# A change to a kernel

A Trainium2 kernel in raw Bass. Each change is traced through the code before it is run; then its result is given, and at the end why.

## The inputs

From the reference program:

~~~python
D_MODEL = 1024
BATCH = 1
SEQ = 512
DEPTH = 2
D_CONV = D_MODEL
CONV_WIDTH = 3
RET_HEADS = 4
RET_QK_DIM = 128
RET_V_DIM = 256
RET_QK = RET_HEADS * RET_QK_DIM
RET_V = RET_HEADS * RET_V_DIM
CHUNK = 128
ROPE_BASE = 10000.0
D_FF = 4 * D_MODEL
EPS = 1e-6
MAX_START = 1024
IN_SIZES = (D_CONV, D_CONV, D_CONV, RET_QK, RET_QK, RET_V, RET_V, D_MODEL, D_MODEL)
D_IN = 3 * D_CONV + 2 * RET_QK + 2 * RET_V + 2 * D_MODEL
DEPTH_2 = 1
GRID_W = 64
CTX_LEN = 256
N_MIXERS = 2
N_MOD = 6
NORM_EPS = 1e-6
NA_HEADS = 16
NA_HEAD_DIM = D_MODEL // NA_HEADS
NA_WIN_H = 8
NA_WIN_W = 16
HY_FILTER_WIDTH = 64
HY_EMB_DIM = 33
HY_BANDS = (HY_EMB_DIM - 1) // 2
HY_SHORT_WIDTH = 3
HY_DECAY_TARGET = 1e-2
HY_SHORT_DECAY_PCT = 0.3
HY_LONG_DECAY_PCT = 1.5
D_FF_2 = 2816
FFN_CONV_WIDTH = 3
_drawn_inputs = setup_inputs
def setup_inputs(seed=0):
    out = dict(first_inputs(seed))
    for name, value in second_inputs(seed + 1).items():
        if name != "x":
            out[name + "_2"] = value
    return out
def setup_inputs(seed=0):
    import zlib
    import numpy as np
    out = dict(_drawn_inputs(seed))
    spreads = {}
    factors = {'ret_norm': 6.576,
     'norm_final': 2.727,
     'l0_norm1_2': 7.842,
     'l0_na_q_gain_2': 8.0,
     'l0_na_k_gain_2': 8.0,
     'l0_na_rpb_2': 8.0,
     'l0_ffn_conv_b_2': 31.567,
     'l0_norm2_2': 8.0}
    for name, (base, spread) in spreads.items():
        noise = np.random.default_rng([zlib.crc32(name.encode()), seed]).standard_normal(out[name].shape)
        drawn = base * np.exp(spread * noise) if base else spread * noise
        out[name] = __import__('jax').numpy.asarray(drawn.astype(out[name].dtype))
    for name, factor in factors.items():
        out[name] = (out[name] * factor).astype(out[name].dtype)
    return out
~~~

## The kernel

This version passes the check below. Parts that the changes do not touch are left out, as marked.

~~~python
from contextlib import ExitStack
import numpy as np
import concourse.bass as bass
from concourse import mybir
F32 = mybir.dt.float32
F32R = mybir.dt.float32r
I32 = mybir.dt.int32
ACT = mybir.ActivationFunctionType
ALU = mybir.AluOpType
AX_X = mybir.AxisListType.X
P = 128
D = 1024
DT = D // P
S = 512
DEPTH = 2
# ... lines 16 to 18 left out
LOW_COLS = 2 * P
# ... lines 20 to 22 left out
FF = 4 * D
FF_GROUPS = FF // D
V_WIDE = 512
# ... lines 26 to 40 left out
JOB_FF = JOB_O + O_JOBS
FF_GROUP_JOBS = 2 * DT
LAYER_JOBS = JOB_FF + FF_GROUPS * FF_GROUP_JOBS
# ... lines 44 to 50 left out
TILE_FF = TILE_H2 + DT
LAYER_TILES = TILE_FF + FF_GROUPS * DT
# ... lines 53 to 58 left out
MOD_GROUP = MOD_LAYER // FF_GROUPS
MOD_CTX = 2 * DT // FF_GROUPS
MOD_REST = MOD_GROUP - MOD_CTX
MOD_ORDER = [t for g in range(FF_GROUPS) for t in
             [g * MOD_CTX + s for s in range(MOD_CTX)] + [2 * DT + g * MOD_REST + s for s in range(MOD_REST)]]
MOD_ORDER += range(2 * DT + FF_GROUPS * MOD_REST, MOD_TILES)
CTX = 256
GRID_W, GRID_H = 64, S // 64
NH, HD = 16, 64
WIN = 16
# ... lines 69 to 79 left out
HEAD_KEYS = S + CTX
# ... lines 81 to 90 left out
FAST = ((0, 1), (0, 2), (0, 3), (1, 1), (1, 2))
FAST_JOBS = {L * LAYER_JOBS + JOB_FF + g * FF_GROUP_JOBS + 2 * j: (L, g, j)
             for L, g in FAST for j in range(DT // 2)}
PAIR_OF = {n: i for i, n in enumerate(sorted(FAST_JOBS))}
HALF_T = S // 2
HALF_K = DT // 2
T1, T2, T3, T4 = range(4)
PIECES = ("A11", "S3", "S2", "S4", "A12", "S1", "A22")
PLACE = {"A11": 0, "S3": 1, "S2": 2, "S4": 3, "A12": 4, "S1": 6, "A22": 7}
# ... lines 100 to 139 left out
def build(nc, x, ctx_in, weights, mod_weights, params, positions, decay, key_mask, rpb, block_ones, ident, out):
# ... lines 141 to 144 left out
    with ctx:
        sem = lambda name: ctx.enter_context(nc.semaphore(name))
        KB = 1024
        base = -(-nc.sbuf_base // 64) * 64
        def at(name, offset, shape, dt=F32):
# ... lines 150 to 155 left out
        A_hi, A_lo, Af, Alf = pair("A", 48 * KB)
# ... lines 157 to 174 left out
        root_of = lambda h: Alf[:, RH + h, :]
# ... lines 176 to 179 left out
        set_hi = at("set_hi", 160 * KB, [2 * RING, V_WIDE], F32R)
        set_lo = at("set_lo", 176 * KB, [2 * RING, V_WIDE], F32R)
        set_lo_f = at("set_lo_f", 176 * KB, [2 * RING, V_WIDE])
# ... lines 183 to 236 left out
        stat = at("stat", 204 * KB + 4 * PARAMS + 512 + 8 * MOD_TILES + 256, [12])
        MIN, SUM, INV, IDLE = 0, 2, 4, 6
        CTX_BANK, SUM_BANK, SCORE_BANKS, TURN_BANK, OUT_BANK = 2, 3, (4, 5), 6, 7
        ps = ctx.enter_context(nc.psum_tensor("ps", [P, 8, 512], F32))
        NORM_BANK, MOD_BANK, TOKEN_BANK = 4, 5, 6
        mod_turns = ps[:, MOD_BANK:MOD_BANK + 3, :].rearrange("p b (s n) -> p (b s) n", n=P)
        RET_BANKS, VAR_BANK = (4, 5, 1), 0
        O_BANKS = (2, 6)
# ... lines 245 to 250 stand in the diff
        w_lo_ready = sem("w_lo_ready")
        jobs_done = sem("jobs_done")
        bank_free = sem("bank_free")
        tiles_ready = sem("tiles_ready")
        ev_ready = sem("ev_ready")
        ss_ready = sem("ss_ready")
        ms_ready = sem("ms_ready")
        rt_ready = sem("rt_ready")
# ... lines 259 to 306 left out
        mod_reduced = sem("mod_reduced")
# ... lines 308 to 336 left out
        piece_summed = {piece: sem(f"{piece}_summed") for piece in ("S1", "S2", "S3", "S4")}
        piece_high = {piece: sem(f"{piece}_high") for piece in PIECES if piece != "A22"}
        piece_low = {piece: sem(f"{piece}_low") for piece in PIECES if piece != "A22"}
        piece_used = {piece: sem(f"{piece}_used") for piece in PIECES if piece != "S4"}
        first_copied = sem("first_copied")
        second_kept = sem("second_kept")
        third_kept = sem("third_kept")
        c22_added = sem("c22_added")
        c21_added = sem("c21_added")
        diff_ready = sem("diff_ready")
        diff_scaled = sem("diff_scaled")
        t_whole = sem("t_whole")
# ... lines 349 to 354 stand in the diff
        def vector(which, m=0, who=0):
            if who:
                return mod_ctx[:, (which * DT + m) * 2:(which * DT + m) * 2 + 1]
            at_tile = MOD_ORDER.index(which * DT + m)
            return mod[:, at_tile * 2:at_tile * 2 + 1]
        def all_of(which, who=0):
            if who:
                return mod_ctx[:, 2 * which * DT:2 * (which + 1) * DT].rearrange(
# ... lines 363 to 366 left out
            first = MOD_ORDER.index(which * DT)
            return mod[:, 2 * first:2 * (first + DT)].rearrange("p (g s w) -> p g s w", s=MOD_CTX, w=2)[:, :, :, 0]
        def by_tile(ap, first, count, offset=0):
            return ap[:, offset + 2 * first:offset + 2 * (first + count)].rearrange("p (s w) -> p s w", w=2)[:, :, 0]
# ... lines 371 to 382 left out
        def job_of(T, kind):
            return ATT_JOB + 3 * T + ("k", "q", "v").index(kind)
        def ctx_values(T):
            return ps[:, CTX_BANK, CTX:2 * CTX] if T else ps[:, OUT_BANK, 0:CTX]
        def ctx_sums(T):
            return ps[:, CTX_BANK, CTX:2 * CTX] if T else ps[:, SUM_BANK, 0:CTX]
        def place(piece, pair):
            return PLACE[piece] + (2 * (pair % 2) if piece == "S4" else 0)
# ... lines 391 to 396 stand in the diff
            j, i = FAST_JOBS[n][2], PAIR_OF[n]
            if j == 0:
                engine.wait_ge(jobs_done, n + place(piece, i) // 2 + 1)
            elif piece == "S4":
                engine.wait_ge(jobs_done, n + 2)
            else:
                engine.wait_ge(piece_used[piece], i)
        def head_bias(head, kind):
# ... lines 405 to 410 left out
        def _(sp):
# ... lines 412 to 421 left out
            def load_rounds(first, last):
                with sp.Fori(first, last) as i:
# ... lines 424 to 426 left out
            def load(n):
                before = n - RING
                if before - before % 2 in PAIR_OF:
                    if before % 2 == 0:
                        sp.wait_ge(w_lo_ready, before + 2)
                        sp.wait_ge(piece_summed["S1"], PAIR_OF[before] + 1)
# ... lines 433 to 437 left out
            for L, g in FAST:
# ... lines 439 to 471 left out
        def _(pool):
            def low(n, q, hi=None, lo=None, first=False):
                if hi is None:
                    hi, lo = w_hi[:, q, :], w_lo[:, q, :]
                pool.wait_ge(w_hi_ready, n + 1)
                for c in range(V_WIDE if first else 0, BLK, LOW_COLS):
                    last = nc.gpsimd.tensor_tensor(lo[:, c:c + LOW_COLS], w_raw[:, q, c:c + LOW_COLS],
                                                   hi[:, c:c + LOW_COLS].bitcast(F32), ALU.subtract)
                last.then_inc(w_lo_ready, 1)
            def low_rounds(first, last):
                with pool.Fori(first, last) as i:
                    for q in range(RING):
                        low(i * RING + q, q)
            def piece_lows(piece, n):
                i = PAIR_OF[n]
                s = place(piece, i)
                whole = raw_of(piece, n) if piece[0] == "A" else set_lo_f[:, s, :]
                if piece == "S2":
                    pool.wait_ge(piece_summed["S4"], i + 1)
                if piece == "A22":
                    pool.wait_ge(w_hi_ready, n + 2)
                else:
                    pool.wait_ge(piece_high[piece], i + 1)
                for c in range(0, V_WIDE, LOW_COLS):
                    last = nc.gpsimd.tensor_tensor(set_lo[:, s, c:c + LOW_COLS], whole[:, c:c + LOW_COLS],
                                                   set_hi[:, s, c:c + LOW_COLS].bitcast(F32), ALU.subtract)
                if piece == "A22":
# ... lines 499 to 504 stand in the diff
                core = L * LAYER_JOBS + JOB_G + EARLY_G + RING - 1
                low_rounds(L * LAYER_JOBS // RING + (L == 0), core // RING)
                for n in range(core // RING * RING, core):
                    low(n, n % RING)
                for h in range(RH):
                    pool.wait_ge(o_copied, L * RH + (h + 1))
                    nc.gpsimd.tensor_tensor(Alf[:, h, :], Alf[:, h, :], Alf[:, RH + h, :],
                                            ALU.add).then_inc(squares_added, 1)
# ... lines 513 to 515 left out
                for g in range(FF_GROUPS):
                    n = L * LAYER_JOBS + JOB_FF + g * FF_GROUP_JOBS
                    if (L, g) not in FAST:
                        continue
                    low_rounds(done, n // RING)
                    for piece in ("A11", "S2", "A12", "S4", "A22"):
                        piece_lows(piece, n)
                    for j in range(DT // 2):
                        m = n + 2 * j
                        if j + 1 < DT // 2:
# ... lines 526 to 534 stand in the diff
                if head < 2:
                    pool.wait_ge(bias_cleared, 1)
                pool.wait_ge(toep_loaded[head % 2], (head // 2 + 1) * 16)
                if head >= BIAS_SLOTS:
                    T, a = divmod(head - BIAS_SLOTS, 2)
                    pool.wait_ge(min_ready, 2 * STEPS * T + 2 * (STEPS - 1) + a + 1)
                for kind in range(3):
                    n = REAL_KEYS[kind]
                    o = (head % BIAS_SLOTS) * BIAS_LEN + kind * KEYS + REAL[kind].start
                    t = TOEPLITZ_OFF[kind]
                    last = nc.gpsimd.tensor_tensor(
                        bias[:, o:o + n], mask_sb[:, MASK_OFF[kind]:MASK_OFF[kind] + n],
                        toeplitz[:, head % 2, t:t + n], ALU.subtract)
# ... lines 548 to 565 left out
        def _(pe):
# ... lines 567 to 571 left out
            def job(n, q, hi, lo, tiles, kt=DT, bank=None):
                pe.wait_ge(w_lo_ready, n + 1)
                pe.wait_ge(bank_free, n + 1)
                for k in range(kt):
                    if tiles is not None:
                        pe.wait_ge(tiles_ready, tiles + (k + 1))
                    mm = product(ps[:, q if bank is None else bank, :], (w_hi[:, q, k * P:(k + 1) * P], w_lo[:, q, k * P:(k + 1) * P]),
                                 (hi[:, k, :], lo[:, k, :]), k == 0, k == kt - 1)
                mm.then_inc(jobs_done, 1)
            def jobs(n0, count, hi, lo, tiles, kt=DT):
                with pe.Fori(0, count // RING) as i:
                    for q in range(RING):
                        job(n0 + i * RING + q, q, hi, lo, tiles, kt)
            def quarter(piece, n, dst, B, start=False):
                i = PAIR_OF[n]
                s = place(piece, i)
# ... lines 588 to 591 left out
                for k in range(HALF_K):
                    cols = slice(k * P, (k + 1) * P)
                    mm = product(dst, (set_hi[:, s, cols], set_lo[:, s, cols]), B(k), start and k == 0, k == HALF_K - 1, True)
                if piece == "S4":
# ... lines 596 to 598 left out
            def fast_pair(n, part):
                i, q = PAIR_OF[n], n % RING
# ... lines 601 to 609 left out
                elif part == 7:
                    quarter("S3", n, c21, T(T3), start=True)
                elif part == 6:
                    pe.wait_ge(first_copied, i + 1)
                    quarter("S2", n, c12, T(T2))
                elif part == 2:
                    pe.wait_ge(first_copied, i + 1)
                    quarter("A12", n, c11, B21)
                elif part == 5:
                    pe.wait_ge(second_kept, i + 1)
                    quarter("S1", n, c12, T(T1))
                elif part == 4:
                    pe.wait_ge(third_kept, i + 1)
                    quarter("A22", n, c21, T(T4))
                else:
                    pe.wait_ge(c22_added, i + 1)
                    quarter("S4", n, c12, B22)
            def norm_sum(v, by_token=False):
                pe.wait_ge(ss_ready, v + 1)
                if by_token:
                    if v:
                        pe.wait_ge(mod_reduced, v // 2 * FF_GROUPS)
# ... lines 632 to 640 left out
            def first_products():
                pe.wait_ge(h_high, 1)
                pe.wait_ge(first_split, 1)
                for t in range(TOK):
                    nc.tensor.matmul(ps[:, t, :], H_hi[:, 0, t * P:(t + 1) * P], w_hi[:, 0, 0:V_WIDE],
                                     start=True, stop=False)
                pe.wait_ge(tiles_ready, 1)
                for t in range(TOK):
                    nc.tensor.matmul(ps[:, t, :], H_lo[:, 0, t * P:(t + 1) * P], w_hi[:, 0, 0:V_WIDE],
                                     start=False, stop=False)
                pe.wait_ge(first_low, 1)
# ... lines 652 to 665 stand in the diff
                    mm.then_inc(jobs_done, 1)
            def value_jobs(L, n0, tiles):
                pe.wait_ge(bank_free, n0 + RING)
                for i in range(V_JOBS // RING):
                    if i == 1:
                        pe.wait_ge(rt_ready, 2 * L + 1)
                        if L:
                            pe.wait_ge(mod_read, L)
                    for q in range(RING):
# ... lines 675 to 679 left out
                        elif halves:
# ... lines 681 to 683 left out
                        for kk in range(1 if halves and q == 0 else 0, V_TILES):
# ... lines 685 to 687 left out
                            pe.wait_ge(tiles_ready, tiles + (k + 1))
# ... lines 689 to 694 left out
            def attention(L, n):
# ... lines 696 to 698 left out
                def scores(u):
                    h, j = divmod(u, TOK)
                    if j == 0:
                        pe.wait_ge(tiles_ready, L * LAYER_TILES + TILE_QK + 2 * (h + 1))
# ... lines 703 to 705 left out
                    product(ps[:, RET_BANKS[u % 3], 0:S - j * P], (A_hi[:, RH + h, k_tile], A_lo[:, RH + h, k_tile]),
                            (A_hi[:, h, j * P:S], A_lo[:, h, j * P:S]), True, True).then_inc(sc_ready, 1)
# ... lines 708 to 720 left out
                def variance(h):
# ... lines 722 to 724 left out
                    nc.tensor.matmul(ps[:, VAR_BANK, :], ones[:, :], Alf[:, h, :], start=True,
# ... lines 726 to 748 left out
            for L in range(DEPTH):
# ... lines 750 to 764 left out
                            job(n + JOB_MIX + i * RING + q, q, H_hi, H_lo, tiles + TILE_H)
                        else:
                            job(n + JOB_MIX + i * RING + q, q, B_hi, B_lo, tiles + TILE_BZ)
                jobs(n + JOB_O, O_JOBS, A_hi, A_lo, tiles + TILE_MIX)
                for g in range(FF_GROUPS):
                    hi, lo = (C_hi, C_lo) if (L, g) == (DEPTH - 1, FF_GROUPS - 1) else (A_hi, A_lo)
                    ng = n + JOB_FF + g * FF_GROUP_JOBS
                    ready = tiles + TILE_FF + g * DT
# ... lines 773 to 782 stand in the diff
                            fast_pair(m, 6)
                            if j:
                                fast_pair(m - 2, 3)
                            fast_pair(m, 5 if j == DT // 2 - 1 else 2)
# ... lines 787 to 796 stand in the diff
                            job(ng + DT + m, m % RING, hi, lo, None)
                    elif g == 0:
                        job(ng, 0, H_hi, H_lo, tiles + TILE_H2)
                        norm_sum(2 * L + 1)
                        for m in range(1, DT):
                            job(ng + m, m % RING, H_hi, H_lo, tiles + TILE_H2)
                    elif L == DEPTH - 1 and g == FF_GROUPS - 1:
                        for m in range(DT):
                            job(ng + m, m % RING, H_hi, H_lo, tiles + TILE_H2)
# ... lines 806 to 809 left out
                    else:
                        jobs(ng, DT, H_hi, H_lo, tiles + TILE_H2)
                    if (L, g) not in FAST:
                        jobs(ng + DT, DT, hi, lo, ready)
                    pe.wait_ge(mod_summed, L * FF_GROUPS + g + 1)
                    if L == 0 and g == 0:
                        pe.wait_ge(ident_loaded, 16)
                    pe.wait_ge(mod_reduced, L * FF_GROUPS + g)
# ... lines 818 to 827 left out
            def dense(T, kind, first, last):
                n = job_of(T, kind)
                if first == 0:
# ... lines 831 to 837 left out
                for k in range(first, last):
                    if T == 0 and kind == "k":
                        pe.wait_ge(tiles_ready, ATT_TILE + (k + 1))
# ... lines 841 to 844 left out
            def dense_ctx(T, kind):
# ... lines 846 to 853 left out
                elif T:
# ... lines 855 to 861 left out
            def head_sums(T, kind):
# ... lines 863 to 866 left out
                elif kind == "k":
# ... lines 868 to 888 left out
            def scores(g):
# ... lines 890 to 896 left out
                first = (T % 2) * HEAD_KEYS + KEY0[i]
                for a, (l, r) in enumerate(((0, 0), (0, 1), (1, 0))):
                    for head in range(2):
                        rows = slice(HD * head, HD * head + HD)
                        mm = nc.tensor.matmul(
                            ps[:, SCORE_BANKS[head], :], (q_hi, q_lo)[l][rows, T % 2, i * P:(i + 1) * P],
                            (k_hi, k_lo)[r][rows, first:first + 2 * step].rearrange("p (a n) -> p a n", n=step)[:, :, 0:KEYS],
# ... lines 904 to 932 left out
            def output(m, first, last):
                if first == 0:
# ... lines 935 to 941 left out
                for k in range(first, last):
                    pe.wait_ge(o_split, k + 1)
                    mm = product(ps[:, m, :], weight_tiles(WO_JOB + m, k), (B_hi[:, k, :], A_lo[:, k, :]),
# ... lines 945 to 947 left out
            def output_ahead(first, last):
                if first == 0:
                    pe.wait_ge(w_lo_ready, WO_JOB + WO_AHEAD + 1)
                    pe.wait_ge(min_ready, 2 * STEPS * TILES)
                for k in range(first, last):
                    pe.wait_ge(o_split, k + 1)
                    mm = product(ps[:, WO_BANK, :], (wo_hi[:, k * P:(k + 1) * P], wo_lo[:, k * P:(k + 1) * P]),
                                 (B_hi[:, k, :], A_lo[:, k, :]), k == 0, k == DT - 1)
# ... lines 956 to 964 left out
            def pair_job(n, q0, ready, counted, hi, lo):
                pe.wait_ge(w_lo_ready, n + q0 + 2)
                pe.wait_ge(bank_free, n + q0 + 2)
                for k in range(DT):
                    pe.wait_ge(ready, counted + k + 1)
                    for q in range(q0, q0 + 2):
                        mm = product(ps[:, q, :], weight_tiles(n + q, k), (hi[:, k, :], lo[:, k, :]),
# ... lines 972 to 990 left out
            pe.wait_ge(mod_reduced, DEPTH * FF_GROUPS)
# ... lines 992 to 1090 left out
            for k in range(DT):
                mm = product(ps[:, 1, :], (w5_hi[:, k * P:(k + 1) * P], w5_lo[:, k * P:(k + 1) * P]),
                             (B_hi[:, k, :], A_lo[:, k, :]), k == 0, k == DT - 1)
            mm.then_inc(jobs_done, 1)
            for m in range(WO_AHEAD + 2, DT):
                job(WO_JOB + m, m % RING, B_hi, A_lo, None)
            n, tile = FF2_ROUND * RING, ATT_TILE + 2 * DT
            for g, kt in enumerate(FF2_GROUPS):
                hi, lo = ((A_hi, A_lo), (B_hi, B_lo))[g % 2]
                if g == 0:
# ... lines 1101 to 1103 left out
                    pair_job(n, 2, tiles_ready, ATT_TILE + DT, H_hi, H_lo)
# ... lines 1105 to 1107 left out
                jobs(n + 2 * kt, DT, hi, lo, tile, kt)
# ... lines 1109 to 1111 left out
        def _(act):
# ... lines 1113 to 1168 left out
                    ahead(r, q)
            def piece_highs(piece, n):
                i = PAIR_OF[n]
                s = place(piece, i)
                if piece[0] == "A":
                    block = n + (piece[1] == "2")
                    act.wait_ge(w_loaded[block % RING], (block // RING + 1) * 16)
                    free_of(act, piece, n)
# ... lines 1177 to 1183 stand in the diff
                else:
                    high.then_inc(piece_high[piece], 1)
            def copy_first(n):
                q = n % RING
                act.wait_ge(piece_used["A11"], PAIR_OF[n] + 1)
                nc.scalar.activation(ps[:, q + 1, 0:HALF_T], ps[:, q, 0:HALF_T], ACT.Copy).then_inc(first_copied, 1)
            def keep_second(n):
                i = PAIR_OF[n]
                act.wait_ge(piece_used["S2"], i + 1)
# ... lines 1193 to 1195 left out
            def keep_third(n):
                i = PAIR_OF[n]
                act.wait_ge(piece_used["S3"], i + 1)
# ... lines 1199 to 1201 left out
            def squares_of(n, t):
                i, m = PAIR_OF[n], 2 * FAST_JOBS[n][2] + t
                act.wait_ge(bank_free, n + RING + 2 - t)
                nc.scalar.activation(Alf[:, m, :], E[:, t, :], ACT.Square)
                nc.scalar.activation(A_hi[:, m, :], E[:, t, :], ACT.Square).then_inc(e_squared, 1)
            def block_high(n, last_pair=None):
# ... lines 1208 to 1211 left out
                else:
                    act.wait_ge(piece_used["S3"], PAIR_OF[last_pair] + 1)
                nc.scalar.activation(w_hi[:, s, :], w_raw[:, s, :], ACT.Copy).then_inc(w_hi_ready, 1)
            def fast_up(n0):
                for j in range(DT // 2):
                    n = n0 + 2 * j
                    more = j + 1 < DT // 2
                    copy_first(n)
                    if j:
                        piece_highs("S1", n)
                    if more:
                        piece_highs("A11", n + 2)
                    keep_third(n)
                    if more:
                        piece_highs("S3", n + 2)
                    if j:
                        piece_highs("A22", n)
                    if not more:
# ... lines 1230 to 1233 left out
                    if more:
                        piece_highs("S2", n + 2)
                        piece_highs("S4", n + 2)
                    if j:
                        squares_of(n - 2, 0)
                    if more:
                        piece_highs("A12", n + 2)
# ... lines 1241 to 1245 left out
            def down_high(n0, m, L, g):
                if m + 3 < DT:
                    block_high(n0 + m + 3)
                elif (L, g + 1) in FAST:
                    first = n0 + DT
                    for piece in (("A11", "S3"), ("S2", "S4"), ("A12",))[m - 5]:
                        piece_highs(piece, first)
                    if m == DT - 1:
                        piece_highs("S1", first)
                        piece_highs("A22", first)
                else:
                    block_high(n0 + m + 3)
            def scaled_halves(L):
                gain = lambda k: par[:, PAR_NORM2 + L * PAR_LAYER + k:PAR_NORM2 + L * PAR_LAYER + k + 1]
                for k in range(HALF_K):
                    last = nc.scalar.activation(T_lo_f[:, T3, k, :], X[:, k, HALF_T:S], ACT.Copy, scale=gain(k))
                last.then_inc(diff_scaled, 1)
                act.wait_ge(diff_ready, L + 1)
                for k in range(HALF_K):
                    last = nc.scalar.activation(T_lo_f[:, T1, k, :], T_lo_f[:, T1, k, :], ACT.Copy, scale=gain(k))
# ... lines 1266 to 1283 left out
            def first_half(q, half):
                if q == 0 and half == 0:
                    act.wait_ge(first_weights_loaded, 16)
                elif q == 0 or half == 0:
# ... lines 1288 to 1292 left out
            for j in range(X_PARTS):
                part = slice(j * X_PART, (j + 1) * X_PART)
                for m in range(j * X_PART, (j + 1) * X_PART):
                    if m == 0:
                        act.wait_ge(first_tile_loaded, 16)
                    elif m == 1 or m % X_PART == 0:
# ... lines 1299 to 1312 left out
            for L in range(DEPTH):
# ... lines 1314 to 1326 left out
                def turned_high(job):
                    act.wait_ge(qk_turned, L * QK_JOBS + job + 1)
                    nc.scalar.activation(A_hi[:, qk_place(job), :], Alf[:, qk_place(job), :],
# ... lines 1330 to 1349 left out
                for h in range(RH):
                    act.wait_ge(pv_done, L * (RH * TOK) + TOK * (h + 1))
                    for t in range(2):
                        nc.scalar.activation(Clf[:, 2 * h + t, :], ps[:, O_BANKS[h % 2] + t, :], ACT.Copy)
                        sq = nc.scalar.activation(Alf[:, h + RH * t, :], ps[:, O_BANKS[h % 2] + t, :], ACT.Square)
# ... lines 1355 to 1367 left out
                for g in range(FF_GROUPS):
                    rg = r + (JOB_FF + g * FF_GROUP_JOBS) // RING
                    act.wait_ge(mod_used, L * FF_GROUPS + g + 1)
                    act.dma_start(mod_w[:, :, :], mod_weights[L * FF_GROUPS + g]).then_inc(mod_loaded, 16)
                    if (L, g) in FAST:
                        fast_up(rg * RING)
                    elif g == 0:
                        norm_round(rg, 2 * L + 1)
                        scaled_halves(L)
                        for q in range(RING):
                            ahead(rg + 1, q)
                            t_highs(L, (T3, T1, T2, T4)[q])
                    elif L == DEPTH - 1 and g == FF_GROUPS - 1:
# ... lines 1381 to 1397 left out
                    if g < FF_GROUPS - 1:
# ... lines 1399 to 1410 left out
            act.wait_ge(mod_used, DEPTH * FF_GROUPS + 1)
# ... lines 1412 to 1562 left out
        def _(dve):
            fence = dve.drain
            V = nc.vector
            def split(whole, hi, lo, ready=tiles_ready):
                fence()
                V.tensor_copy(hi, whole)
                fence()
                V.tensor_tensor(lo, whole, hi.bitcast(F32), ALU.subtract).then_inc(ready, 1)
# ... lines 1571 to 1581 left out
            def stream_low(v, m, gain):
                dve.wait_ge(h_high, v * DT + (m + 1))
                V.scalar_tensor_tensor(out=H_lo[:, m, :], in0=X[:, m, :], scalar=gain(m), in1=H_hi[:, m, :].bitcast(F32),
                                       op0=ALU.mult, op1=ALU.subtract).then_inc(tiles_ready, 1)
# ... lines 1586 to 1656 left out
            def first_low_half(q):
                dve.wait_ge(first_split, q + 1)
                V.tensor_tensor(w_lo[:, q, 0:V_WIDE], w_raw[:, q, 0:V_WIDE], w_hi[:, q, 0:V_WIDE].bitcast(F32),
                                ALU.subtract).then_inc(first_low, 1)
# ... lines 1661 to 1690 left out
            for L in range(DEPTH):
# ... lines 1692 to 1698 left out
                def value_low(tile):
                    dve.wait_ge(v_high, L * V_JOBS + tile + 1)
                    V.tensor_tensor(V_lo[:, tile % TOK, v_columns(tile)], centered(tile),
                                    V_hi[:, tile % TOK, v_columns(tile)].bitcast(F32),
                                    ALU.subtract).then_inc(tiles_ready, 1)
# ... lines 1704 to 1731 left out
                def turned_low(job):
                    m = qk_place(job)
                    dve.wait_ge(qk_high, L * QK_JOBS + job + 1)
                    V.tensor_tensor(A_lo[:, m, :], Alf[:, m, :], A_hi[:, m, :].bitcast(F32),
                                    ALU.subtract).then_inc(tiles_ready, 1)
                for job in range(QK_JOBS):
# ... lines 1738 to 1746 left out
                    V.tensor_tensor(Alf[:, qk_place(job), :], Cf[:, 0, :], Cf[:, 1, :], ALU.add).then_inc(qk_turned, 1)
# ... lines 1748 to 1816 left out
                with dve.Fori(0, PAIR_JOBS // RING) as i:
                    for q in range(0, RING, 2):
# ... lines 1819 to 1821 left out
                        V.tensor_tensor(Alf[:, i * 2 + q // 2, :], Af[:, q, :], ps[:, q + 1, :],
                                        ALU.mult).then_inc(bank_free, 1)
                with dve.Fori(0, PAIR_JOBS // RING) as i:
                    for q in range(0, RING, 2):
# ... lines 1826 to 1831 left out
                        V.tensor_tensor(Alf[:, m, :], Cf[:, 4, :], Alf[:, m, :], ALU.add)
                        split(Alf[:, m, :], A_hi[:, m, :], A_lo[:, m, :])
# ... lines 1834 to 1845 left out
                def ctx_low(m):
                    dve.wait_ge(hc_high, m + 1)
                    V.scalar_tensor_tensor(out=HC_lo[:, m, :], in0=HC_lo_f[:, m, :], scalar=vector(SH1, m, 1),
                                           in1=HC_hi[:, m, :].bitcast(F32), op0=ALU.add,
                                           op1=ALU.subtract).then_inc(hc_ready, 1)
                def t_diffs():
                    V.tensor_tensor(T_lo_f[:, T1, :, :], X[:, 0:HALF_K, HALF_T:S], X[:, 0:HALF_K, 0:HALF_T],
                                    ALU.subtract).then_inc(diff_ready, 1)
                def t_sums(t):
                    dve.wait_ge(diff_scaled, 2 * L + (1 if t == T3 else 2))
                    fence()
                    half = slice(0, HALF_T) if t == T4 else slice(HALF_T, S)
                    for k in range(HALF_K):
                        last = V.scalar_tensor_tensor(out=T_lo_f[:, t, k, :], in0=X[:, HALF_K + k, half],
                                                      scalar=column(PAR_NORM2 + HALF_K + k, L),
                                                      in1=T_lo_f[:, {T3: T3, T2: T1, T4: T2}[t], k, :],
                                                      op0=ALU.mult, op1=ALU.subtract)
                    last.then_inc(t_whole, 1)
                def t_lows(t):
                    dve.wait_ge(t_high, 4 * L + (2, 3, 1, 4)[t])
                    V.tensor_tensor(T_lo[:, t, :, :], T_lo_f[:, t, :, :], T_hi[:, t, :, :].bitcast(F32),
                                    ALU.subtract).then_inc(t_ready, 1)
# ... lines 1868 to 1885 stand in the diff
                            if opening:
                                t_step(s)
                            q, m = s % RING, i * RING + s
                            if context and s == 2:
                                dve.wait_ge(ctx_squared, 1)
                                V.tensor_reduce(ctx_sum[:, :], ctx_sq[:, :, :].rearrange("p k t -> p t k"), AX_X,
                                                ALU.add).then_inc(ctx_ss_ready, 1)
                            if context and s == 5:
# ... lines 1894 to 1901 left out
                            V.scalar_tensor_tensor(out=lo_f[:, m, :], in0=E[:, q % 2, :], scalar=0.0, in1=E[:, q % 2, :],
                                                   op0=ALU.max, op1=ALU.mult)
                            split(lo_f[:, m, :], hi[:, m, :], lo[:, m, :])
                def sum_of(piece, n):
                    i = PAIR_OF[n]
                    s = place(piece, i)
                    a11, a12 = (w_raw[:, n % RING, h * V_WIDE:(h + 1) * V_WIDE] for h in range(2))
                    a21, a22 = (w_raw[:, (n + 1) % RING, h * V_WIDE:(h + 1) * V_WIDE] for h in range(2))
# ... lines 1910 to 1927 stand in the diff
                    dve.wait_ge(third_kept, i + 1)
                    dve.wait_ge(piece_used["S1"], i + 1)
                    V.tensor_tensor(second_out[:, HALF_T:S], ps[:, n % RING + 1, 0:HALF_T], kept[:, 1, :],
                                    ALU.add).then_inc(c22_added, 1)
                def second_of(n):
                    i = PAIR_OF[n]
                    dve.wait_ge(piece_used["A22"], i + 1)
                    V.tensor_tensor(second_out[:, 0:HALF_T], ps[:, THIRD_BANK[i % 2], 0:HALF_T], kept[:, 0, :],
                                    ALU.add).then_inc(c21_added, 1)
                    fence()
                    V.scalar_tensor_tensor(out=E[:, 1, :], in0=second_out[:, :], scalar=0.0, in1=rstd[:, :],
                                           op0=ALU.max, op1=ALU.mult).then_inc(bank_free, 1)
                def first_of(n):
                    q = n % RING
                    dve.wait_ge(jobs_done, n + 2 + RING)
                    V.scalar_tensor_tensor(out=halves(E[:, 0, :]), in0=ps[:, q:q + 2, 0:HALF_T],
                                           scalar=0.0, in1=halves(rstd[:, :]), op0=ALU.max,
                                           op1=ALU.mult).then_inc(bank_free, 1)
                def fast_low(n, t):
# ... lines 1947 to 1953 stand in the diff
                        more = j + 1 < DT // 2
                        if j:
                            add_c22(n - 2)
                            sum_of("S1", n)
                        if more:
                            sum_of("S3", n + 2)
                        if j:
# ... lines 1961 to 1973 stand in the diff
                    first_of(last)
                    fast_low(last, 1)
                    fast_low(last, 0)
                def first_pair(n, m):
                    if m == 4:
                        sum_of("S3", n)
                    elif m == 5:
                        sum_of("S2", n)
                        sum_of("S4", n)
                        sum_low("S3", n)
                    elif m == 7:
                        sum_of("S1", n)
                        sum_low("S1", n)
                def mod_step(g, k):
                    if k == 0:
                        dve.wait_ge(mod_loaded, (L * FF_GROUPS + g + 1) * 16)
# ... lines 1990 to 1998 left out
                                                          scalar=cond[:, k, who:who + 1], in1=acc,
                                                          op0=ALU.mult, op1=ALU.add)
                    return step
                def ff_down(rg, g):
                    last_group = g == FF_GROUPS - 1
                    gain = lambda m: column(PAR_NORM1 + m, L + 1)
                    for m in range(DT):
                        step = mod_step(g, m)
# ... lines 2007 to 2012 stand in the diff
                            fence()
                        elif L == DEPTH - 1:
                            if m < 6:
                                ctx_block(2 + m)
                            if m == 6:
                                ctx_low(DT - 1)
                            if m:
                                finish_last(m - 1)
                        elif m:
# ... lines 2022 to 2024 left out
                    elif last_group:
                        finish_stream(2 * L + 2, DT - 1, gain).then_inc(ss_ready, 1)
                for g in range(FF_GROUPS):
                    rg = r + (JOB_FF + g * FF_GROUP_JOBS) // RING
                    very_last = (L, g) == (DEPTH - 1, FF_GROUPS - 1)
                    if (L, g) in FAST:
                        fast_up(rg * RING)
                    else:
                        ff_up(rg, *((C_hi, C_lo, Clf) if very_last else (A_hi, A_lo, Alf)),
                              context=very_last, opening=g == 0)
                    ff_down(rg + DT // RING, g)
                    dve.wait_ge(mod_used, L * FF_GROUPS + g + 2)
                    first = (L * FF_GROUPS + g) * MOD_GROUP
                    reduced = V.tensor_reduce(by_tile(mod, first, MOD_GROUP), mod_turns[:, 0:MOD_GROUP, :], AX_X, ALU.add)
# ... lines 2039 to 2041 left out
                    reduced.then_inc(mod_reduced, 1)
# ... lines 2043 to 2056 left out
                else:
# ... lines 2058 to 2061 left out
                    V.tensor_tensor(by_step[:, :, :, 1], all_of(SH2), by_step[:, :, :, 0].bitcast(F32),
                                    ALU.subtract).then_inc(shift_split, 1)
# ... lines 2064 to 2076 left out
            def shifted_low(m, count, shift):
                dve.wait_ge(h_high, (DEPTH * 2 + (shift == SH2)) * DT + count + 1)
                V.scalar_tensor_tensor(out=H_lo[:, m, :], in0=Hlf[:, m, :], scalar=vector(shift, m),
                                       in1=H_hi[:, m, :].bitcast(F32), op0=ALU.add,
                                       op1=ALU.subtract).then_inc(tiles_ready, 1)
# ... lines 2082 to 2107 left out
            def item_parts(T, kind):
                if kind == "q":
                    return [x[:, T % 2, :] for x in (q_lo_f, q_hi, q_lo)]
                first = (T % 2) * HEAD_KEYS + (S if kind == "kc" else 0)
                return [x[:, first:first + (CTX if kind == "kc" else S)] for x in (k_lo_f, k_hi, k_lo)]
            def item_scaled(T, kind):
                root, gain = {"kc": (sq_kc, par[:, PAR_KG:PAR_KG + 1]), "k": (sq_k, par[:, PAR_KG:PAR_KG + 1]),
                              "q": (sq_q, gains[:, 3 * DT:3 * DT + 1])}[kind]
                whole = item_parts(T, kind)[0]
# ... lines 2117 to 2120 left out
                V.scalar_tensor_tensor(out=whole, in0=whole, scalar=gain, in1=root[:, :], op0=ALU.mult, op1=ALU.mult)
            def item_split(T, kind):
                whole, hi, lo = item_parts(T, kind)
                split(whole, hi, lo, item_ready[kind])
# ... lines 2125 to 2145 left out
            def values_turned(T, part):
                first, count = 4 * part, 4 - part
                dve.wait_ge(v_mm, 2 * T + part + 1)
                V.tensor_copy(v_sb[:, T % 2, first:first + count, :].rearrange("p a v -> p (a v)"),
                              ps[:, SUM_BANK, 0:count * P]).then_inc(v_ready, 1)
            def output(T):
# ... lines 2152 to 2154 left out
                V.tensor_tensor(A_lo[:, T, :], ps[:, OUT_BANK, :], B_hi[:, T, :].bitcast(F32),
                                ALU.subtract).then_inc(o_split, 1)
# ... lines 2157 to 2195 left out
            def wo_part(m):
                fence()
                dve.wait_ge(wo_high, m + 1)
                V.scalar_tensor_tensor(out=C_lo[:, m, :], in0=X[:, m, :], scalar=gains[:, 2 * DT + m:2 * DT + m + 1],
                                       in1=C_hi[:, m, :].bitcast(F32), op0=ALU.mult,
                                       op1=ALU.subtract).then_inc(wo_parts, 1)
# ... lines 2202 to 2228 left out
            for g, kt in enumerate(FF2_GROUPS):
                hi, lo, lo_f = ((A_hi, A_lo, Alf), (B_hi, B_lo, Blf))[g % 2]
                def pair(i, t):
# ... lines 2232 to 2250 left out
                    split(lo_f[:, k, :], hi[:, k, :], lo[:, k, :])
# ... lines 2252 to 2277 left out
def hybrid_stream(w_in, w_conv_out, w_ret_out, w_o, w_up, w_down):
    t = tiles_of(w_in)
    conv_b, conv_c, conv_u = t[0:DT], t[DT:2 * DT], t[2 * DT:3 * DT]
    at = 3 * DT
# ... lines 2282 to 2289 left out
    for i in range(FF_GROUPS):
# ... lines 2291 to 2313 left out
def key_masks():
    masks = []
    for tile, kind in ((0, 0), (1, 1), (3, 2)):
        qc = tile * (P // GRID_H) + np.arange(P) // GRID_H
        kc = (KEY0[tile] + np.arange(KEYS)) // GRID_H
        first = np.clip(qc - WIN // 2, 0, GRID_W - WIN)[:, None]
        masks.append(np.where((kc >= first) & (kc < first + WIN), 0.0, MASKED)[:, REAL[kind]])
# ... lines 2321 to 2372 left out
~~~

## The check

Each version is built for the chip and then run in the instruction-level simulator with its race detector on. The run must end, and the outputs must be finite and agree with the reference within bounds. A version can fail by a data race, a semaphore race, a deadlock, NaN or inf, wrong values, a read of memory that it has not written, or a refusal by the build. The simulator fills memory that was never written with NaN and refuses most reads of bytes that still belong to an earlier tile.

## Change 1, to the kernel above

~~~diff
--- before.py
+++ after.py
@@ -245,6 +245,7 @@
         WO_BANK, SHIFT_BANK = 5, 6
         EARLY_BANKS = (0, 6)
         THIRD_BANK = (4, 7)
+        SUM_OF_BANK = {"S3": 5, "S4": 5, "S2": 6, "S1": 6}
         WARM_UP = 14
         w_loaded = [sem(f"w_loaded{q}") for q in range(RING)]
         w_hi_ready = sem("w_hi_ready")
@@ -349,6 +350,7 @@
         t_high = sem("t_high")
         t_ready = sem("t_ready")
         e_squared = sem("e_squared")
+        early_lows = sem("early_lows")
         conv_ready = sem("conv_ready")
         out_stored = sem("out_stored")
         by_group = mod[:, :].rearrange("p (g s w) -> p g s w", s=MOD_GROUP, w=2)
@@ -391,6 +393,10 @@
         def raw_of(piece, n):
             block, half = {"A11": (0, 0), "A12": (0, 1), "A22": (1, 1)}[piece]
             return w_raw[:, (n + block) % RING, half * V_WIDE:(half + 1) * V_WIDE]
+        def sum_place(piece, n):
+            if FAST_JOBS[n][2] == 0:
+                return set_lo_f[:, place(piece, PAIR_OF[n]), :]
+            return ps[:, SUM_OF_BANK[piece], :]
         def halves(ap):
             return ap.rearrange("p (a n) -> p a n", n=HALF_T)
         def free_of(engine, piece, n):
@@ -499,6 +505,13 @@
                     last.then_inc(w_lo_ready, 2)
                 else:
                     last.then_inc(piece_low[piece], 1)
+            def tile_lows(n, t):
+                m = 2 * FAST_JOBS[n][2] + t
+                pool.wait_ge(e_squared, 2 * PAIR_OF[n] + 2 - t)
+                for c in range(0, S, LOW_COLS):
+                    last = nc.gpsimd.tensor_tensor(A_lo[:, m, c:c + LOW_COLS], Alf[:, m, c:c + LOW_COLS],
+                                                   A_hi[:, m, c:c + LOW_COLS].bitcast(F32), ALU.subtract)
+                last.then_inc(early_lows, 1)
             for n in range(RING):
                 low(n, n, first=n < 2)
             for L in range(DEPTH):
@@ -526,9 +539,10 @@
                             piece_lows("A11", m + 2)
                         if j:
                             piece_lows("A22", m)
+                            tile_lows(m - 2, 1)
+                            tile_lows(m - 2, 0)
                         if j + 1 < DT // 2:
-                            for piece in ("S2", "S4", "A12"):
-                                piece_lows(piece, m + 2)
+                            piece_lows("A12", m + 2)
                     done = (n + DT) // RING
                 low_rounds(done, (L + 1) * LAYER_JOBS // RING)
             def head_biases(head):
@@ -652,14 +666,17 @@
                 for t in range(TOK):
                     nc.tensor.matmul(ps[:, t, :], H_hi[:, 0, t * P:(t + 1) * P], w_lo[:, 0, 0:V_WIDE],
                                      start=False, stop=False)
-            def down_part(n, first, last, hi, lo, ready):
+            def down_part(L, g, n, first, last, hi, lo, ready):
                 q = n % RING
                 if first == 0:
                     pe.wait_ge(w_lo_ready, n + 1)
                     pe.wait_ge(bank_free, n + 2 - n % 2)
                 for at in range(first, last):
                     k = READY_ORDER[at]
-                    pe.wait_ge(tiles_ready, ready + at + 1)
+                    if at < 6:
+                        pe.wait_ge(early_lows, 6 * FAST.index((L, g)) + at + 1)
+                    else:
+                        pe.wait_ge(tiles_ready, ready + at + 1)
                     mm = product(ps[:, q, :], (w_hi[:, q, k * P:(k + 1) * P], w_lo[:, q, k * P:(k + 1) * P]),
                                  (hi[:, k, :], lo[:, k, :]), at == 0, at == DT - 1)
                 if last == DT:
@@ -773,10 +790,11 @@
                     if (L, g) in FAST:
                         if g == 1:
                             pe.wait_ge(t_ready, 4 * (L + 1))
-                        pe.wait_ge(mod_reduced, L * FF_GROUPS + g)
                         pairs = [ng + 2 * j for j in range(DT // 2)]
                         for j, m in enumerate(pairs):
                             fast_pair(m, 1)
+                            if j == 1:
+                                pe.wait_ge(mod_reduced, L * FF_GROUPS + g)
                             fast_pair(m, 7)
                             if j:
                                 fast_pair(m - 2, 4)
@@ -787,10 +805,10 @@
                             fast_pair(m, 2 if j == DT // 2 - 1 else 5)
                         fast_pair(pairs[-1], 4)
                         fast_pair(pairs[-1], 3)
-                        down_part(ng + DT, 0, 6, hi, lo, ready)
-                        down_part(ng + DT + 1, 0, 6, hi, lo, ready)
-                        down_part(ng + DT, 6, DT, hi, lo, ready)
-                        down_part(ng + DT + 1, 6, DT, hi, lo, ready)
+                        down_part(L, g, ng + DT, 0, 6, hi, lo, ready)
+                        down_part(L, g, ng + DT + 1, 0, 6, hi, lo, ready)
+                        down_part(L, g, ng + DT, 6, DT, hi, lo, ready)
+                        down_part(L, g, ng + DT + 1, 6, DT, hi, lo, ready)
                         for m in range(2, DT):
                             if m == 2:
                                 pe.wait_ge(bank_free, ng + DT + m + 2)
@@ -1177,7 +1195,9 @@
                     whole = raw_of(piece, n)
                 else:
                     act.wait_ge(piece_summed[piece], i + 1)
-                    whole = set_lo_f[:, s, :]
+                    if FAST_JOBS[n][2]:
+                        free_of(act, piece, n)
+                    whole = sum_place(piece, n)
                 high = nc.scalar.activation(set_hi[:, s, :], whole, ACT.Copy)
                 if piece == "A22":
                     high.then_inc(w_hi_ready, 2)
@@ -1868,18 +1888,12 @@
                 def t_step(s):
                     if s == 0:
                         t_diffs()
-                    elif s == 1:
+                    elif s == 2:
                         t_sums(T3)
-                    elif s == 2:
+                    elif s == 4:
                         t_sums(T2)
-                        t_lows(T3)
-                    elif s == 3:
+                    elif s == 6:
                         t_sums(T4)
-                        t_lows(T1)
-                    elif s == 5:
-                        t_lows(T2)
-                    elif s == 6:
-                        t_lows(T4)
                 def ff_up(rg, hi, lo, lo_f, context=False, opening=False):
                     with dve.Fori(0, 1 if context or opening else DT // RING) as i:
                         for s in range(DT if context or opening else RING):
@@ -1910,18 +1924,18 @@
                     if piece == "S3":
                         for b in range(n, n + 2):
                             dve.wait_ge(w_loaded[b % RING], (b // RING + 1) * 16)
-                    else:
-                        fence()
-                    free_of(dve, piece, n)
-                    a, b, op = {"S3": (a11, a21, ALU.subtract), "S2": (a22, set_lo_f[:, place("S3", i), :], ALU.subtract),
-                                "S4": (a12, set_lo_f[:, place("S2", i), :], ALU.subtract),
+                    fence()
+                    if FAST_JOBS[n][2] == 0:
+                        free_of(dve, piece, n)
+                    a, b, op = {"S3": (a11, a21, ALU.subtract), "S2": (a22, sum_place("S3", n), ALU.subtract),
+                                "S4": (a12, sum_place("S2", n), ALU.subtract),
                                 "S1": (a21, a22, ALU.add)}[piece]
-                    V.tensor_tensor(set_lo_f[:, s, :], a, b, op).then_inc(piece_summed[piece], 1)
+                    V.tensor_tensor(sum_place(piece, n), a, b, op).then_inc(piece_summed[piece], 1)
                 def sum_low(piece, n):
                     i = PAIR_OF[n]
                     s = place(piece, i)
                     dve.wait_ge(piece_high[piece], i + 1)
-                    V.tensor_tensor(set_lo[:, s, :], set_lo_f[:, s, :], set_hi[:, s, :].bitcast(F32),
+                    V.tensor_tensor(set_lo[:, s, :], sum_place(piece, n), set_hi[:, s, :].bitcast(F32),
                                     ALU.subtract).then_inc(piece_low[piece], 1)
                 def add_c22(n):
                     i = PAIR_OF[n]
@@ -1947,7 +1961,7 @@
                     m = 2 * FAST_JOBS[n][2] + t
                     dve.wait_ge(e_squared, 2 * PAIR_OF[n] + 2 - t)
                     V.tensor_tensor(A_lo[:, m, :], Alf[:, m, :], A_hi[:, m, :].bitcast(F32),
-                                    ALU.subtract).then_inc(tiles_ready, 1)
+                                    ALU.subtract).then_inc(tiles_ready, DT - 1 if t else 1)
                 def fast_up(n0):
                     for j in range(DT // 2):
                         n = n0 + 2 * j
@@ -1961,13 +1975,14 @@
                             sum_low("S1", n)
                             second_of(n - 2)
                         if more:
+                            sum_low("S3", n + 2)
                             sum_of("S2", n + 2)
+                            sum_low("S2", n + 2)
                             sum_of("S4", n + 2)
-                            sum_low("S3", n + 2)
                         if j:
                             first_of(n - 2)
-                            fast_low(n - 2, 1)
-                            fast_low(n - 2, 0)
+                        if more:
+                            sum_low("S4", n + 2)
                     last = n0 + DT - 2
                     add_c22(last)
                     second_of(last)
@@ -2007,6 +2022,8 @@
                         if m == DT - 1:
                             step.then_inc(mod_summed, 1)
                         add_to_stream(rg + m // RING, m // RING, m % RING)
+                        if g == 0 and 0 < m < 5:
+                            t_lows((T3, T1, T2, T4)[m - 1])
                         if (L, g + 1) in FAST:
                             first_pair((rg + DT // RING) * RING, m)
                         if not last_group:
~~~

### Trace

1. Hunks in order.
 - `SUM_OF_BANK`: S3 and S4 to PSUM bank 5, S2 and S1 to bank 6. New semaphore `early_lows`.
 - `sum_place`: the first pair of a group keeps `set_lo_f`; later pairs use PSUM.
 - Pool: new `tile_lows` on `A_lo`; only `A12` stays in the loop, so the lows of S2 and S4 for pairs j>0 leave Pool.
 - PE: `down_part` waits on `early_lows` for its first six tiles; `mod_reduced` moves to j == 1.
 - ACT: `piece_highs` gains `free_of` and reads `sum_place`.
 - DVE: `t_lows` move to `ff_down` of g == 0. `sum_of` always fences. `sum_low` also serves S2 and S4. `fast_low` leaves the loop and increments by 7 or 1.

2. Are banks 5 and 6 free? `mod_turns` covers banks 5 to 7. DVE reduces it at the end of a group, then fences before the first PSUM `sum_of` of the next. PE writes the next turns after `mod_summed`, which DVE raises in `ff_down`, after every PSUM sum and low. Each ACT read has been awaited by a `sum_low`. Pairs use banks 0 to 3 and `THIRD_BANK` (4, 7). The j=0 pair has an even index, so bank 4; bank 7 is first written by part 7 of j=1, directly after the moved `mod_reduced` wait. The banks are free.

3. Can DVE and ACT meet in one bank? Trip 0: S3 is written to bank 5, and `sum_low("S3")` waits for ACT's S3 high. S2 reads bank 5 and writes 6; `sum_low("S2")` waits for ACT. S4 reads 6 and writes 5, and `sum_low("S4")` waits for ACT. Trip 1: S1 writes 6 and S3 writes 5, while ACT has at most S1 of bank 6 to read; `sum_low("S1")` waits for it before S2 rewrites 6. No collision is found.

4. `tiles_ready`: 7 + 1 = 8 = DT per group, in the order t=1 then t=0, so `ready + 7` and `ready + 8` are met in turn. `early_lows`: three pairs times two tiles gives 6 per FAST group, matching `6 * FAST.index((L, g)) + at + 1`. `e_squared` reaches 2i+1 for t=1 and 2i+2 for t=0, as `tile_lows` expects. Counts agree.

5. `t_lows` order T3, T1, T2, T4 waits `t_high` 1, 2, 3, 4. PE needs `t_ready` 4(L+1) only at g == 1. That closes.

6. Deadlock? In DVE trip j, `sum_low("S2", n+2)` needs ACT's high, which needs `piece_used["S2"]` of pair n. PE's S2(n) comes after A22(n-2), which needs Pool's `A22` low from trip j-1. ACT's S4 high needs the pair before n finished, whose S4 needs `c22_added`, raised at the head of DVE trip j. Pool's A12(n+2) waits for squares of n-2, which need `first_of(n-2)`, and DVE reaches that without A12(n+2). No cycle on printed lines.

7. Who increments `piece_low` now? Before, all S2 and S4 lows came from Pool, in one stream. Now Pool raises them for j=0 (`for piece in ("A11", "S2", "A12", "S4", "A22")`) and DVE for j=1 to 3. Can DVE's increment for pair 4k+1 overtake Pool's for 4k?
 S2: ACT's S2 high of pair 4k+1 waits `piece_used["S2"]` ≥ 4k+1, so PE has consumed S2(4k), which needs its low. Taking the omitted head of `quarter` as the consumer's wait on `piece_low`, S2 is ordered.

8. S4 takes another branch of `free_of`: `engine.wait_ge(jobs_done, n + 2)`. `first_of` shows that pair n finished is `n + 2 + RING`, so this is the finish of a job four places earlier. With first job f and n = f+2, it asks for f+4, which is only the end of the previous group's jobs. It says nothing about pair 4k's S4.
 Other paths into DVE's `sum_low("S4", f+2)` in trip 0: ACT has passed `copy_first(f)` (A11 used), `keep_third` (S3 used) and S2 high (S2 used). PE has therefore run parts 1, 7 and 6 of pair 4k. Those need Pool's A11 and S2 lows and DVE's own S3 low. Pool's A12 and S4 lows follow S2 in Pool's stream and nothing so far needs them. At j=0 DVE skips `first_of` and `second_of`.
 So DVE's `.then_inc(piece_low[piece], 1)` for S4 of 4k+1 and Pool's for S4 of 4k are unordered. `piece_low["S4"]` can reach 4k+1 by either increment, and PE's use of S4(4k) could start before `set_lo` holds its low part. S4 alternates places 3 and 5, so no slot conflict orders them either. PE's `c22_added` wait is raised by DVE and does not involve Pool's S4 low.

9. WAR on E: the removed `fast_low(n - 2, t)` made DVE wait for `e_squared`. Within trips 0 to 2, waits on later ACT highs (S1, S2, S4) replace it. For the last pair, `first_of(last)` writes `E[:, 0, :]` with waits on `jobs_done`, `third_kept` and S1 used, hence `second_kept`. Pool's A22(last) precedes its `tile_lows`, so through Pool PE carries no news of squares of pair 2. Whether `keep_second(last)` comes before or after `squares_of(n - 2, 0)` lies in omitted lines under `if not more:`. A data race there is possible but not settled.

10. Slots: `set_lo` by `sum_low` follows ACT's `free_of` plus `piece_high`, so earlier PE reads are over. `w_raw` reload waits for S1 summed and the A22 low, which follow S4's sum and A12's low. These close.

11. Weighing: step 8 appears in the first FAST group, at trip 0, on every schedule as a missing order. Step 9 comes later and depends on unseen lines. The forecast is a semaphore race on `piece_low["S4"]`, with a data race on E or on `set_lo` second.

Verdict before the run: it fails with a semaphore race (chance of passing: 27 in 100).

### Result

The version failed with a data race.

~~~text
RaceCondition: Single-core race (core 0)
WRITE(E_97) without proper synchronization with prior op READ(E_97) which is Activation instruction #273, but this WRITE is only synchronized with Activation instructions through #271.
Prior Instruction I-12825 : ACT Activation out=[dt.float32r@A_hi_54_set+2048:[[4096, 128], [1, 512]]] in=[dt.float32@E_97_set:[[2048, 128], [1, 512]], 0, 1, 0] func=ActivationFunctionType.Square  update:S[e_squared]++1
Current Instruction I-16177 : DVE TensorScalarPtr wait:S[jobs_done]>=116 out=[dt.float32@E_97_set:[[2048, 128], [1, 512]]] in=[dt.float32@ps_set+1024:[[4096, 128], [512, 2], [1, 256]], 0, dt.float32@rstd_78_set:[[512, 128], [1, 512]]] op0=AluOpType.max reverse0=False op1=AluOpType.mult reverse1=False apply_transpose=False is_tensor_scalar_addr=False is_scalar_tensor_tensor=True is_tensor_tensor_scan=False negate_second_output=False  update:S[bank_free]++1
~~~

## Trying a fix

Step 9: `first_of(last)` overwrites `E[:, 0, :]` (instruction I-16177) before `squares_of(n - 2, 0)` finishes (ACT #273, ordered only through #271). An `e_squared` wait in `second_of` precedes both E writes. Step 8's `piece_low["S4"]` increments need ordering too, supplied in `sum_low`.

~~~diff
--- before.py
+++ after.py
@@ -1936,4 +1936,5 @@
                     s = place(piece, i)
                     dve.wait_ge(piece_high[piece], i + 1)
+                    dve.wait_ge(piece_low[piece], i)
                     V.tensor_tensor(set_lo[:, s, :], sum_place(piece, n), set_hi[:, s, :].bitcast(F32),
                                     ALU.subtract).then_inc(piece_low[piece], 1)
@@ -1947,4 +1948,5 @@
                     i = PAIR_OF[n]
                     dve.wait_ge(piece_used["A22"], i + 1)
+                    dve.wait_ge(e_squared, 2 * i)
                     V.tensor_tensor(second_out[:, 0:HALF_T], ps[:, THIRD_BANK[i % 2], 0:HALF_T], kept[:, 0, :],
                                     ALU.add).then_inc(c21_added, 1)
~~~

Both squares of every earlier pair raise `e_squared` to 2i, so neither half of E is overwritten early. The older code waited for the same count sooner, so no cycle is expected. The `piece_low` wait orders DVE's increment behind Pool's; Pool's S4 low for the first pair needs nothing from that trip. The remaining risk is another lost ordering hidden behind this message, likely in left-out lines. Passing is the more probable outcome. Chance of passing: 70 in 100.

The patched version passed the check.

The passing run, off-chip, confirms the E fault is cured; no run tested the `sum_low` hunk alone. "need ordering too" guesses at left-out lines in `quarter`: PE takes part 4 before part 3, and Pool lowers S4 before A22, so that wait is likely redundant for the use of S4. In `second_of` a count of 2i − 1 would cover its own write of `E[:, 1, :]`; the full 2i is needed for the later write of `E[:, 0, :]` in `first_of`, which has no `e_squared` wait of its own.

## Why change 1 failed

The rule comes from the Trainium skill's overview: engines run independently, and unsynchronised access to the same memory is a real hazard. Before the change, `fast_low(n - 2, 0)` in the last trip made DVE wait for the square before `first_of(last)`. For earlier pairs `sum_low("S1", n)` still waits on an ACT high issued after the squares; after the loop nothing does so. A chip could square overwritten data.

The trace in hindsight. Step 9 found the pair, buffer and removed wait, then left it as "possible but not settled", and step 11 ranked it second. The printed code shows no wait that replaces `fast_low`'s for `first_of(last)`. PE takes part 5 before part 2 only in the last trip (`5 if j == DT // 2 - 1 else 2`), a hint that `second_kept` comes early there and does not cover `squares_of(n - 2, 0)`.

Step 8's arithmetic on n + 2 holds, but its conclusion that PE could use S4(4k) before `set_lo` holds its low part went too far. It stopped at "nothing so far needs them". In the next trip PE runs `fast_pair(m - 2, 4)` before `fast_pair(m - 2, 3)`. Part 4 needs Pool's A22 low, as step 6 assumed, and Pool makes S4's low before A22's. The two increments are still unordered with each other, but the data is there when PE reads it, provided that the left-out head of `quarter` waits for A22's low. Safe data does not by itself rule out a semaphore race: for a wait for at least a count, an increment that it did not count, and that the waiting engine did not already know complete, can race when it is ordered after neither the wait nor the counted increments. The message reports only E. The patched version orders the increments as well, so its pass does not show that they raced.

To carry over. When work moves to another engine, list the buffers that its removed wait also protected, and look for a replacement at every trip, including the last, where waits on the next trip's work no longer exist.
